# A change to a kernel

A Trainium2 kernel in raw Bass. Each change is traced through the code before it is run; then its result is given, and at the end why.

## The inputs

From the reference program:

~~~python
D_MODEL = 1024
BATCH = 1
SEQ = 256
DEPTH = 2
N_A = DEPTH // 2
N_B = DEPTH - N_A
D_FF = 2816
LRU_WIDTH = D_MODEL
LRU_BLOCKS = 4
LRU_BW = LRU_WIDTH // LRU_BLOCKS
CONV_W = 4
LRU_C = 8.0
N_HEADS = 16
HEAD_DIM = 64
D_ATTN = N_HEADS * HEAD_DIM
Q_BLOCK = 128
EPS = 1e-6
GRID_W = 64
CTX_LEN = 256
FOUR_GROUPS = 4
FOUR_GC = D_MODEL // 8
FOUR_WIDTH = FOUR_GROUPS * FOUR_GC
NA_HEADS = 8
NA_HEAD_DIM = D_MODEL // 16
NA_WIDTH = NA_HEADS * NA_HEAD_DIM
NA_WIN_ROWS = 8
NA_WIN_COLS = 16
POOL_SIZES = (2, 4, 8, 16)
POOL_GC = D_MODEL // len(POOL_SIZES)
MLP_HIDDEN = 4 * D_MODEL
N_MOD = 6
RMS_EPS = 1e-6
N_EVEN = (DEPTH + 1) // 2
N_ODD = DEPTH // 2
_drawn_inputs = setup_inputs
def setup_inputs(seed=0):
    out = dict(first_inputs(seed))
    for name, value in second_inputs(seed + 1).items():
        if name != "x":
            out[name + "_2"] = value
    return out
def setup_inputs(seed=0):
    import zlib
    import numpy as np
    out = dict(_drawn_inputs(seed))
    spreads = {}
    factors = {'ffn1_norm': 8.0,
     'mix_norm': 4.568,
     'a_b_r': 8.0,
     'a_b_i': 8.0,
     'kv_norm': 5.112,
     'k_norm': 8.0,
     'q_norm': 8.0,
     'ffn2_norm': 8.0,
     'norm1_g_2': 7.466,
     'norm2_g_2': 14.7,
     'q_norm_g_2': 24.853,
     'k_norm_g_2': 8.0,
     'rpb_2': 64.0,
     'pool_scale_2': 28.168}
    for name, (base, spread) in spreads.items():
        noise = np.random.default_rng([zlib.crc32(name.encode()), seed]).standard_normal(out[name].shape)
        drawn = base * np.exp(spread * noise) if base else spread * noise
        out[name] = __import__('jax').numpy.asarray(drawn.astype(out[name].dtype))
    for name, factor in factors.items():
        out[name] = (out[name] * factor).astype(out[name].dtype)
    return out
~~~

## The kernel

This version passes the check below. Parts that the changes do not touch are left out, as marked.

~~~python
from contextlib import ExitStack
import numpy as np
from concourse import bass, mybir
F32 = mybir.dt.float32
F32R = mybir.dt.float32r
ALU = mybir.AluOpType
ACT = mybir.ActivationFunctionType
AX_X = mybir.AxisListType.X
P = 128
D = 1024
T = 256
NC = D // P
# ... lines 13 to 28 left out
HOME = {"ffn0": range(0, 4), "ffn1": range(4, 8), "ffn2": range(8, 13), "ffn3": range(13, 18), "mlp0": range(18, 22),
        "mlp1": range(22, 24)}
CTX_GROUPS = [[0, 1], [4, 5]]
MODS_AT = {"ffn0": [0] * 6 + [1] * 16, "ffn1": [0] * 6 + [1] * 16, "ffn2": [0] * 4 + [1, 1, 2, 1, 2, 1] + [1] * 12,
           "ffn3": [0] * 4 + [1, 1, 2, 1, 2, 1] + [1] * 12, "mlp0": [0] * 6 + [2] * 8 + [0] * 2, "mlp1": [0] * 6 + [1] * 8 + [0] * 2}
ORDER = {}
for _name, _mods in MODS_AT.items():
# ... lines 36 to 38 left out
    for _j, _m in enumerate(_mods):
# ... lines 40 to 46 left out
PHASES = [("ffn0", 0), ("rec", 8), ("gates", 12), ("wout", 8), ("ffn1", 0),
          ("k", 8), ("v", 8), ("ffn2", 0), ("q", 8), ("wo", 8), ("ffn3", 0),
          ("k2", 4), ("f2", 4), ("q2", 4), ("v2", 4), ("four", 2), ("woe", 8), ("mlp0", 0), ("pool", 2), ("mlp1", 0)]
# ... lines 50 to 61 left out
for _name, _groups in HOME.items():
    _m = [n for n, (kind, _) in enumerate(ORDER[_name]) if kind == "mod"]
    for _i, _p in enumerate(_m):
        MOD_UNIT[AT[_name] + _p] = (_groups[_i // 4], _i % 4)
MOD_ACC, MOD_FREE = {}, {}
for _name, _groups in HOME.items():
    for _i, _g in enumerate(_groups):
# ... lines 69 to 74 left out
WHOLE = (AT["wout"], AT["wout"] + 1)
# ... lines 76 to 80 left out
COL = {n: NC * i for i, n in enumerate(SMALL)}
# ... lines 82 to 91 left out
TY = {n: NC * i for i, n in enumerate(["cond", "cond2", "negabs", "e", "den", "q", "q2", "poly", "sp4", "nsp4", "relu",
                                       "G1", "Gc", "G2", "H1", "H2", "Gp", "s", "na", "na_rest", "tok", "tok_scale", "s_third", "s_one", "brh", "bih", "kcol", "kh", "kh1", "kh2", "kh3",
                                       "ky", "ky1", "ky2", "ky3"])}
OPS = {n: i for i, n in enumerate("ffn0 mix0 y ffn1 kv ffn2 mix1 att ffn3 even mixed mlp0 pool mlp1".split())}
ACC = {n: i for i, n in enumerate("ffn0 rec gate wout ffn1 k v ffn2 q wo ffn3 k2 fq2 v2 woe mlp0 pool mlp1".split())}
RD = {n: i for i, n in enumerate("ffn0 rec gate wout ffn1 k v ffn2 wo ffn3 k2 fq2 v2 woe mlp0 pool mlp1".split())}
NORMS = "start ffn0 wout ffn1 ctx ffn2 wo ffn3 woe pool".split()
NRM = {n: i for i, n in enumerate(NORMS)}
NORM_BANK = {n: 0 for n in ("start", "wout", "ctx", "wo", "ffn3", "woe", "pool")}
PE_SUMS = ["ffn3"]
POOL_SUMS = {"ctx": 0}
# ... lines 103 to 108 stand in the diff
ATT_PUMP = [AT["wo"] + 4, AT["wo"] + 6] + [AT["ffn3"] + _g for _g in range(6)]
ATT_LO = [AT["wo"] + _n for _n in (2, 2, 3, 5, 7, 9, 11, 13)]
PLAIN = 4
WIDE = 9
TOKENS = MLS - 2
UP_BANK = [4, 5, 7, 6] + [4 + 2 * (_j % 2) for _j in range(PLAIN, FFS)]
NA_PUMP = [AT["woe"] + _n for _n in (4, 5, 6, 7, 8, 9, 9, 10)]
# ... lines 116 to 120 left out
TURN_AT = {"ffn0": 0, "ffn1": 1, "ffn2": 2, "ffn3": 3, "mlp0": 4, "mlp1": 5}
FF_TOKENS = FFS - 3
STEPS = {"ffn0": 0, "ffn1": FFS, "ffn2": 2 * FFS, "ffn3": 3 * FFS, "mlp0": 4 * FFS, "mlp1": 4 * FFS + MLS}
class Signals:
    def __init__(self, sem):
# ... lines 126 to 138 left out
        self.operand_hi = sem("operand_hi")
        self.operand_ready = sem("operand_ready")
        self.acc_ready = sem("acc_ready")
        self.acc_read = sem("acc_read")
# ... lines 143 to 148 left out
        self.root_ready = sem("root_ready")
        self.up_ready = sem("up_ready")
        self.up_scaled = sem("up_scaled")
        self.up_copied = sem("up_copied")
        self.both_full = sem("both_full")
# ... lines 154 to 159 stand in the diff
        self.gated = sem("gated")
        self.relu_done = sem("relu_done")
        self.shift_hi = sem("shift_hi")
        self.shift_lo = sem("shift_lo")
        self.hid_f32 = sem("hid_f32")
# ... lines 165 to 265 left out
def build(nc, stream, x_in, ctx_in, small, consts, late, poolmat, tab, out):
    with ExitStack() as es:
# ... lines 268 to 286 left out
        psum = es.enter_context(nc.psum_tensor("psum", [P, 8, 512], F32))
# ... lines 288 to 290 left out
        u_hif = u_t[:, 0:4 * NC * T].bitcast(F32).rearrange("p (k t) -> p k t", k=NC)[:, :, T:3 * T]
# ... lines 292 to 296 left out
        tok_home = {"ffn0": buf[2][:, :].rearrange("p (k t) -> p k t", k=4), "ffn1": buf[2][:, :].rearrange("p (k t) -> p k t", k=4), "ffn2": buf[3][:, :].rearrange("p (k t) -> p k t", k=4), "ffn3": buf[2][:, :].rearrange("p (k t) -> p k t", k=4),
                    "mlp0": buf[1][:, :].rearrange("p (k t) -> p k t", k=4), "mlp1": buf[1][:, :].rearrange("p (k t) -> p k t", k=4)}
# ... lines 299 to 329 left out
        def col(name, k=0, n=1):
            return prm[:, COL[name] + k:COL[name] + k + n]
# ... lines 332 to 337 left out
        def u_lo(k, t0=0, t1=None):
            t1 = t0 + T if t1 is None else t1
            at = 0 if t0 < T else 2 * T
            return u_all[:, k, at + t0:at + t1]
        def half(b):
            return slice(b * 512, (b + 1) * 512)
        def bank2(b):
            return psum[:, b, :].rearrange("p (k t) -> p k t", k=2)
        def over2(row):
            return row.unsqueeze(1).broadcast_to([P, 2, T])
        def sem(name):
            return es.enter_context(nc.semaphore(name))
        S = Signals(sem)
# ... lines 351 to 373 left out
        def _(pool):
# ... lines 375 to 404 left out
            for n, name in enumerate(NORMS):
                if name == "ffn0":
                    sum_groups("ffn0")
                if name == "ctx":
                    pool.wait_ge(S.acc_ready, 4 * ACC["wout"] + 4)
                    pool.dma_start(buf[3][:, :], ctx_in).then_inc(S.ctx_in, 16)
                    sum_groups("ffn1")
                if name == "woe":
                    sum_groups("ffn2")
                    sum_groups("ffn3")
                    pool.wait_ge(S.acc_ready, 4 * ACC["ffn3"] + 4)
# ... lines 416 to 419 left out
                if name == "pool":
                    pool.wait_ge(S.na_max, 16)
                    pool.dma_start(buf[2][:, :], poolmat).then_inc(S.poolmat_in, 16)
                    sum_groups("mlp0")
# ... lines 424 to 427 left out
        def _(act):
# ... lines 429 to 449 left out
                    split_hi(nxt[0])
                    nxt[0] += 1
            def x_updated(name, b):
                if name == "start":
                    act.wait_ge(S.x_front_in if b < 2 else S.x_rest_in, 16)
# ... lines 455 to 460 stand in the diff
                sc.activation(buf[4][:, half(b)], src[:, half(b)], ACT.Square).then_inc(S.sq_ready, 1)
            def root(name):
                act.wait_ge(S.ms_ready, NRM[name] + 1)
# ... lines 464 to 471 stand in the diff
                        square(NRM[name], x_t, b)
                pump_to(early - 1)
                if norm and name in ROOTS:
                    root(name)
            def norm_only(name, early=0):
                for b in range(4):
                    x_updated(name, b)
# ... lines 479 to 481 left out
            def normed_operand(n, shift):
                for k in range(NC):
                    act.wait_ge(S.full_ready, NC * n + k + 1)
                    sc.activation(u_hi[:, k, 0:T], ck(buf[3])[:, k, :], ACT.Identity, bias=shift(k))\
                      .then_inc(S.operand_hi, 1)
# ... lines 487 to 490 left out
            def swiglu(name):
# ... lines 492 to 505 left out
                for j in range(FFS - 2):
                    hidden(j, unit_at(name, "down", j) if j >= 2 else 0)
                    pump_to(c0 + RING + j if j < 2 else unit_at(name, "down", j))
                    if name == "ffn2" and CTX_FROM <= j < CTX_FROM + NC:
# ... lines 510 to 513 left out
                pump_to(end_of(name) + 3)
            def context_hi(k):
                act.wait_ge(S.ctx_full, k + 1)
                sc.activation(u_hi[:, k, T:2 * T], ck(buf[3])[:, k, :], ACT.Identity, bias=part(0, 0, k, 1))\
                  .then_inc(S.ctx_hi, 1)
            def shift_operand(l):
# ... lines 520 to 527 stand in the diff
                square(NRM[name], x_t, b)
            def sqrelu(name):
                c0, h0, m = AT[name], STEPS[name], int(name == "mlp1")
                assert nxt[0] == c0 + AHEAD + 2
                last = min(end_of(name) + 4, UNITS)
                def pumped(j):
# ... lines 534 to 562 left out
                for j in range(3, MLS):
# ... lines 564 to 574 left out
                    if name == "mlp0" and j == 8:
                        sc.activation(ps_hi, part(1, 0).unsqueeze(2).broadcast_to([P, NC, 2]), ACT.Copy)\
                          .then_inc(S.pool_shift_hi, 1)
            def first_hi(b):
                x_updated("start", b)
                for k in (2 * b, 2 * b + 1):
                    sc.activation(u_hi[:, k, 0:T], x[:, k, :], ACT.Identity, scale=col("ffn1_0", k))\
                      .then_inc(S.operand_hi, 1)
# ... lines 583 to 593 left out
            sc.activation(ty("cond", n=16), col("cond", n=16), ACT.Silu).then_inc(S.cond_silu, 1)
# ... lines 595 to 600 left out
            for b in range(4):
                act.wait_ge(S.acc_read, 4 * RD["rec"] + b + 1)
                for k in (2 * b, 2 * b + 1):
                    sc.activation(xc[:, k, :], pad[:, k, 0:T], ACT.Identity, bias=col("cb", k), scale=col("cw0", k))\
# ... lines 605 to 610 left out
            def r_gate(n):
# ... lines 612 to 614 left out
                for k in (2 * n, 2 * n + 1):
                    sc.activation(r[:, k, :], bank2(n)[:, k % 2, :], ACT.Tanh, bias=ty("brh", k), scale=0.5).then_inc(S.r_read, 1)
            def i_gate(n):
                act.wait_ge(S.i_ready, n + 1)
                for k in (2 * n, 2 * n + 1):
                    sc.activation(ig[:, k, :], bank2(n)[:, k % 2, :], ACT.Tanh, bias=ty("bih", k), scale=0.5).then_inc(S.i_read, 1)
# ... lines 621 to 633 left out
            def gelu(b):
                act.wait_ge(S.acc_read, 4 * RD["gate"] + b + 1)
                sc.activation(buf[1][:, half(b)], buf[1][:, half(b)], ACT.Gelu_apprx_tanh).then_inc(S.gelu_done, 1)
            def y_hi(b):
                act.wait_ge(S.lru_y, b + 1)
                sc.activation(u_hi[:, 2 * b:2 * b + 2, 0:T], ck(buf[1])[:, 2 * b:2 * b + 2, :], ACT.Copy)\
                  .then_inc(S.operand_hi, 4 if b == 1 else 2)
# ... lines 641 to 688 left out
            for b in range(4):
                act.wait_ge(S.acc_ready, 4 * ACC["k"] + b + 1)
# ... lines 691 to 694 left out
            for b in range(4):
                act.wait_ge(S.k_turned, b + 1)
                sc.activation(buf[1][:, half(b)], psum[:, b, :], ACT.Identity, scale=col("kg")).then_inc(S.k_out, 1)
# ... lines 698 to 708 left out
            def q_squares(h):
                for tt in range(2):
                    act.wait_ge(S.acc_ready, 4 * ACC["q"] + 2 * h + tt + 1)
# ... lines 712 to 718 left out
            def q_channels(h):
                for b in (2 * h, 2 * h + 1):
                    act.wait_ge(S.q_turned, b + 1)
                    sc.activation(buf[0][:, half(b)], psum[:, b, :], ACT.Identity, scale=col("qg")).then_inc(S.q_out, 1)
# ... lines 723 to 727 left out
            act.wait_ge(S.mod_summed, HOME["ffn2"][-1] + 1)
# ... lines 729 to 750 left out
            def attended_hi(g):
                act.wait_ge(S.o_ready, g + 1)
                sc.activation(u_hi[:, g, 0:T], psum[:, 5, T:2 * T], ACT.Copy).then_inc(S.operand_hi, 1)
# ... lines 754 to 779 left out
            for j in range(4):
                act.wait_ge(S.acc_ready, 4 * ACC["k2"] + j + 1)
# ... lines 782 to 786 left out
            for m in range(4):
                act.wait_ge(S.k2_turned, m + 1)
                sc.activation(buf[1][:, half(m)], psum[:, 4 + m, :], ACT.Identity, scale=col("kg2")).then_inc(S.k2_out, 1)
            pump_to(AT["v2"] + 2)
            for tt in range(2):
                act.wait_ge(S.acc_ready, 4 * ACC["fq2"] + tt + 1)
# ... lines 793 to 805 left out
            def four_hi(g):
                act.wait_ge(S.dft3, g + 1)
                sc.activation(u_hi[:, g, 0:T], psum[:, 7, 0:T], ACT.Copy).then_inc(S.operand_hi, 1)
            dft1_out(0)
            pump_to(AT["woe"])
            for b in range(2):
                act.wait_ge(S.acc_read, 4 * RD["fq2"] + 2 * b + 2)
# ... lines 813 to 829 left out
            for b in range(2):
                sc.activation(buf[0][:, half(2 + b)], psum[:, 4 + b, :], ACT.Identity, scale=col("qg2")).then_inc(S.q2_out, 1)
# ... lines 832 to 844 left out
            def na_hi(m):
                act.wait_ge(S.na_o, m + 1)
                sc.activation(u_hi[:, 4 + m, 0:T], bank2(7)[:, m % 2, :], ACT.Copy).then_inc(S.operand_hi, 1)
            na_exp(0)
            na_exp(1)
            for kt in range(2):
                act.wait_ge(S.acc_ready, 4 * ACC["v2"] + kt + 1)
# ... lines 852 to 863 left out
            pump_to(AT["mlp0"] + AHEAD - 1)
            act.wait_ge(S.acc_ready, 4 * ACC["woe"] + 1)
            shift_operand(0)
            for b in range(4):
                mlp_operand("woe", "G2", b)
            pump_to(AT["mlp0"] + AHEAD + 1)
            root("woe")
            sqrelu("mlp0")
# ... lines 872 to 875 left out
            for b in range(4):
                mlp_hi("mlp0", "H1", b)
# ... lines 878 to 896 left out
            for b in range(4):
                act.wait_ge(S.acc_read, 4 * RD["mlp1"] + b + 1)
                act.dma_start(out[:, half(b)], x_t[:, half(b)]).then_inc(S.out_done, 16)
        @block.vector
        def _(dve):
# ... lines 902 to 908 left out
            def split_lo(c):
# ... lines 910 to 918 left out
                ve.tensor_tensor(w_lo[:, u], raw[:, u], w_hi[:, u].bitcast(F32), ALU.subtract).then_inc(S.lo_ready, 1)
            macs = [0]
            def accumulate(acc, w, k, which):
                c = ty("cond", 2 * k + which)
# ... lines 923 to 962 left out
            def acc_ready(name, b):
                dve.wait_ge(S.acc_ready, 4 * ACC[name] + b + 1)
# ... lines 965 to 970 left out
            def rms(name):
                n = NRM[name]
                dve.wait_ge(S.ms_psum, n + 1)
                ve.tensor_scalar(ms[:, 0:T], psum[:, NORM_BANK.get(name, 7), 0:T], 1.0 / D, EPS, ALU.mult, ALU.add)\
                  .then_inc(S.ms_ready, 1)
                dve.wait_ge(S.ms_ready, n + 1)
# ... lines 977 to 984 stand in the diff
                                                      ALU.mult, ALU.add)
                    else:
                        for k in (2 * b, 2 * b + 1):
                            ins = ve.scalar_tensor_tensor(x[:, k, :], bank2(b)[:, k % 2, :], coef(k), x[:, k, :],
                                                          ALU.mult, ALU.add)
                    ins.then_inc(S.acc_read, 1)
            def gain_operand_lo(op, gain, first=0, end=NC):
                for k in range(first, end):
                    dve.wait_ge(S.operand_hi, NC * OPS[op] + k + 1)
                    ve.scalar_tensor_tensor(u_lo(k), x[:, k, :], col(gain, k), u_hif[:, k, 0:T],
                                            ALU.mult, ALU.subtract).then_inc(S.operand_ready, 1)
            def add_squares(name, b):
                dve.wait_ge(S.sq_ready, 4 * NRM[name] + b + 1)
                if b:
                    a = buf[4][:, half(0)]
                    link(ve.tensor_tensor(a, a, buf[4][:, half(b)], ALU.add))
# ... lines 1001 to 1017 stand in the diff
                    acc_ready(name, b)
                    ve.scalar_tensor_tensor(x_t[:, half(b)], psum[:, b, :], coef, x_t[:, half(b)], ALU.mult, ALU.add)\
                      .then_inc(S.acc_read, 1)
                def low(b):
                    for k in (2 * b, 2 * b + 1):
                        dve.wait_ge(S.operand_hi, NC * OPS[op] + k + 1)
                        ve.scalar_tensor_tensor(u_lo(k, t0), x[:, k, :], col(gain, k), u_hif[:, k, t0:t0 + T], ALU.mult, ALU.subtract)\
                          .then_inc(S.operand_ready, 1)
                update(0)
                update(1)
                low(0)
                update(2)
                update(3)
                for b in range(1, 4):
                    low(b)
                for b in range(4):
                    add_squares(name, b)
            def shift_operand(l):
# ... lines 1036 to 1043 stand in the diff
            def normed_operand(op, gain, shift):
                v = ck(buf[3])
                for b in range(5):
                    if b < 4:
                        for k in (2 * b, 2 * b + 1):
                            ve.scalar_tensor_tensor(v[:, k, :], x[:, k, :], gain(k), rstd[:, :], ALU.mult, ALU.mult)\
                              .then_inc(S.full_ready, 1)
                    if b:
                        for k in (2 * b - 2, 2 * b - 1):
                            dve.wait_ge(S.operand_hi, NC * OPS[op] + k + 1)
                            ve.scalar_tensor_tensor(u_lo(k), v[:, k, :], shift(k), u_hif[:, k, 0:T],
                                                    ALU.add, ALU.subtract).then_inc(S.operand_ready, 1)
# ... lines 1056 to 1069 left out
            def swiglu(name):
                c0, h0 = AT[name], STEPS[name]
                def hidden(j, between=0):
                    dve.wait_ge(S.up_ready, h0 + j + 1)
                    b, both = UP_BANK[j], t2.rearrange("p (k t) -> p k t", k=2)
                    if j < PLAIN:
                        ve.tensor_tensor(both, bank2(b), over2(rstd[:, :]), ALU.mult).then_inc(S.up_scaled, 1)
# ... lines 1077 to 1087 left out
                    ve.tensor_tensor(ff_lo[:, j % 4, :], h32[:, 0:T], ff_hif[:, j % 4, :], ALU.subtract)\
                      .then_inc(S.hid_ready, 1)
                for j in range(FFS - 2):
                    hidden(j, unit_at(name, "down", j) - 1 if j >= 3 else 0)
                    pump_to(c0 + RING + j if j < 2 else unit_at(name, "down", j) - 1)
                    if name == "ffn2" and CTX_FROM <= j <= CTX_FROM + NC:
# ... lines 1094 to 1100 left out
            def context_operand(k):
# ... lines 1102 to 1105 left out
                if k:
                    dve.wait_ge(S.ctx_hi, k)
                    ve.scalar_tensor_tensor(u_lo(k - 1, T), cx[:, k - 1, :], part(0, 0, k - 1, 1),
                                            u_hif[:, k - 1, T:2 * T], ALU.add, ALU.subtract).then_inc(S.ctx_lo, 1)
# ... lines 1110 to 1114 left out
            def scale_gain(dst, l, n, gain, c=0):
                link(ve.scalar_tensor_tensor(ty(dst, n=NC), part(l, n, c=c), 1.0, col(gain, n=NC), ALU.add, ALU.mult))
            def sqrelu(name):
                c0, h0, m = AT[name], STEPS[name], int(name == "mlp1")
                gain = "H2" if m else "G2"
                assert nxt[0] == c0 + (AHEAD + 2 if name == "mlp0" else AHEAD)
# ... lines 1121 to 1143 left out
                def low(j):
                    dve.wait_ge(S.hid_hi_ready, h0 + j + 1)
                    ve.tensor_tensor(hid_lo[:, j % 2, :], h32, hid_hif[:, j % 2, :], ALU.subtract).then_inc(S.hid_ready, 1)
                v = ck(buf[3])
                def both_full(k):
                    ve.scalar_tensor_tensor(v[:, k, :], x[:, k, :], ty(gain, k), rstd[:, :], ALU.mult, ALU.mult).then_inc(S.both_full, 1)
                def both_lo(k):
                    dve.wait_ge(S.both_hi, NC * m + k + 1)
                    ve.scalar_tensor_tensor(m_both[:, k, T:2 * T], v[:, k, :], part(m, 3, k), m_bothf[:, k, 0:T], ALU.add, ALU.subtract)\
# ... lines 1153 to 1157 left out
                low(0)
# ... lines 1159 to 1161 left out
                low(1)
# ... lines 1163 to 1166 left out
                low(2)
                pump_to(pumped(2))
                for j in range(3, MLS):
# ... lines 1170 to 1178 left out
                    low(j)
# ... lines 1180 to 1189 left out
                    if name == "mlp0" and j == 9:
                        dve.wait_ge(S.pool_shift_hi, 1)
                        ve.tensor_tensor(ps_lo, part(1, 0).unsqueeze(2).broadcast_to([P, NC, 2]), ps_hif, ALU.subtract).then_inc(S.pool_shift_lo, 1)
# ... lines 1193 to 1198 left out
            ve.tensor_scalar(ty("brh", n=NC), col("br", n=NC), 0.5, None, ALU.mult).then_inc(S.lam_ready, 1)
            ve.tensor_scalar(ty("bih", n=NC), col("bi", n=NC), 0.5, None, ALU.mult).then_inc(S.lam_ready, 1)
# ... lines 1201 to 1214 left out
            for b in range(4):
                acc_ready("rec", b)
                ve.tensor_tensor(pad[:, 2 * b:2 * b + 2, CONV - 1:], bank2(b), over2(rstd[:, :]), ALU.mult)\
                  .then_inc(S.acc_read, 1)
            xc = ck(buf[0])
            def xc_lo(b):
                dve.wait_ge(S.xc_hi, b + 1)
                ve.tensor_tensor(u_lo(slice(2 * b, 2 * b + 2), T), xc[:, 2 * b:2 * b + 2, :],
                                 u_hif[:, 2 * b:2 * b + 2, T:2 * T], ALU.subtract).then_inc(S.xc_lo, 1)
# ... lines 1224 to 1247 left out
            def read_gate(b):
                acc_ready("gate", b)
                ve.tensor_tensor(ck(buf[1])[:, 2 * b:2 * b + 2, :], bank2(4 + b), over2(rstd[:, :]), ALU.mult)\
                  .then_inc(S.acc_read, 1)
# ... lines 1252 to 1262 left out
            def y_lo(b):
                dve.wait_ge(S.operand_hi, NC * OPS["y"] + 2 * b + 2)
                ve.tensor_tensor(u_lo(slice(2 * b, 2 * b + 2)), ck(buf[1])[:, 2 * b:2 * b + 2, :],
                                 u_hif[:, 2 * b:2 * b + 2, 0:T], ALU.subtract).then_inc(S.operand_ready, 4 if b == 1 else 2)
# ... lines 1267 to 1331 left out
            for b in range(4):
                ve.tensor_tensor(by_heads(buf[0][:, half(b)]), by_heads(psum[:, b, :]),
                                 ty("ky", 8 * b, 8).unsqueeze(2).broadcast_to([P, 8, HD]), ALU.mult).then_inc(S.acc_read, 1)
            pump_to(AT["ffn2"] + AHEAD - 1)
            for b in range(4):
                acc_ready("v", b)
                ve.tensor_scalar(buf[2][:, half(b)], psum[:, 4 + b, :], ty("kcol", b // 2), None, ALU.mult).then_inc(S.acc_read, 1)
# ... lines 1339 to 1350 left out
            dve.wait_ge(S.ms_psum, NRM["ffn2"] + 1)
# ... lines 1352 to 1392 left out
            def weight_argument(g):
# ... lines 1394 to 1396 left out
                ve.tensor_tensor(z[:, :, T:STICK], z[:, :, T:STICK], bank2(5)[:, 0, :].rearrange("p (h c) -> p h c", h=2),
                                 ALU.subtract).then_inc(S.w_arg, 1)
            def attended_lo(g):
                dve.wait_ge(S.operand_hi, NC * OPS["att"] + g + 1)
                ve.tensor_tensor(u_lo(g), psum[:, 5, T:2 * T], u_hif[:, g, 0:T], ALU.subtract)\
                  .then_inc(S.operand_ready, 1)
# ... lines 1403 to 1440 left out
            scale_gain("G2", 0, 4, "n2_0")
            scale_gain("H1", 1, 1, "n1_1")
            link(ve.tensor_tensor(ty("Gp", n=NC), part(1, 2), col("pscale", n=NC), ALU.mult))
# ... lines 1444 to 1454 left out
            for j in range(4):
                ve.tensor_tensor(by_heads(buf[4][:, half(j)]), by_heads(psum[:, 4 + j, :]),
                                 ty("ky", 8 * j, 8).unsqueeze(2).broadcast_to([P, 8, HD]), ALU.mult).then_inc(S.acc_read, 1)
# ... lines 1458 to 1467 left out
            for b in range(2):
                acc_ready("fq2", 2 + b)
                ve.tensor_copy(buf[0][:, half(2 + b)], psum[:, 2 + b, :]).then_inc(S.acc_read, 2)
            pump_to(AT["woe"])
            def mixed_lo(g):
                dve.wait_ge(S.mixed_hi, g + 1)
                ve.tensor_tensor(hid_lo[:, g % 2, 0:T], psum[:, 6, 0:T], hid_hif[:, g % 2, 0:T], ALU.subtract)\
                  .then_inc(S.mixed_lo, 1)
            def four_lo(g):
                dve.wait_ge(S.operand_hi, NC * OPS["mixed"] + g + 1)
                ve.tensor_tensor(u_lo(g), psum[:, 7, 0:T], u_hif[:, g, 0:T], ALU.subtract)\
                  .then_inc(S.operand_ready, 1)
# ... lines 1480 to 1487 left out
            pump_to(AT["woe"] + 1)
# ... lines 1489 to 1495 left out
            pump_to(AT["woe"] + 2)
# ... lines 1497 to 1501 left out
            def na_scores(i):
# ... lines 1503 to 1511 left out
                ve.tensor_tensor_reduce(na_slots[i % 4].rearrange("p (k t) -> p k t", k=2), bank2(4 + hh), bias,
# ... lines 1513 to 1519 left out
            def na_lo(m):
                dve.wait_ge(S.operand_hi, NC * OPS["mixed"] + 4 + m + 1)
                ve.tensor_tensor(u_lo(4 + m), bank2(7)[:, m % 2, :], u_hif[:, 4 + m, 0:T],
                                 ALU.subtract).then_inc(S.operand_ready, 1)
            na_scores(0)
            na_scores(1)
            for p in range(8):
                na_normalise(2 * p)
                na_normalise(2 * p + 1)
                if p == 0:
                    for kt in range(2, 4):
                        acc_ready("v2", kt)
                        ve.tensor_copy(buf[3][:, half(kt)], psum[:, kt, :]).then_inc(S.acc_read, 2)
# ... lines 1533 to 1537 left out
                pump_to(NA_PUMP[p - 1] if p else AT["woe"] + 3)
                if p % 2 == 0 and p:
                    na_lo(p // 2 - 1)
            na_lo(3)
            pump_to(AT["mlp0"] + AHEAD - 1)
            shift_operand(0)
# ... lines 1544 to 1551 stand in the diff
            sqrelu("mlp0")
            modulation_in(HOME["mlp0"][-1])
            add_bias(1, 24, 40)
            dve.sem_inc(S.mod_biased, 1)
            scale_gain("H2", 1, 4, "n2_1")
# ... lines 1557 to 1563 left out
            for b in range(5):
                if b < 4:
                    update_x("mlp0", lambda k: part(0, 5, k), [b])
                if b:
                    mlp_operand("pool", "H1", b - 1)
# ... lines 1569 to 1580 left out
            def scale_z(g):
                dve.wait_ge(S.shift_copied, g // 2 + 1)
                for qt in range(2):
                    ins = ve.scalar_tensor_tensor(ck(buf[3])[:, 2 * g + qt, :], bank2(4 + g)[:, qt, :], tok_scale[:, qt:qt + 1],
# ... lines 1585 to 1592 left out
            mlp_operand("mlp1", "H2", 0)
            pool_x(1)
            scale_z(3)
            mlp_operand("mlp1", "H2", 1)
            pool_x(2)
            mlp_operand("mlp1", "H2", 2)
# ... lines 1599 to 1601 left out
            mlp_operand("mlp1", "H2", 3)
# ... lines 1603 to 1609 left out
        def _(pe):
# ... lines 1611 to 1613 left out
            def operand(name, k):
                pe.wait_ge(S.operand_ready, NC * OPS[name] + k + 1)
            def read(name, b):
                pe.wait_ge(S.acc_read, 4 * RD[name] + b + 1)
# ... lines 1618 to 1646 left out
            def all_k(c, i, dst, w=T):
                unit_ready(c, i)
                for k in range(NC):
                    hi, lo = (u_hi[:, k, 0:T], u_lo(k)) if w == T else (m_hi[:, k, 0:w], m_lo[:, k, 0:w])
                    ins = product(dst, c, k * P, hi, lo, k == 0, k == NC - 1)
                return ins
            def second_unit(c, dst):
                at = (c % RING) * UNIT
                pe.wait_ge(S.hi_ready, SPLIT[c])
                for k in range(NC):
# ... lines 1657 to 1661 left out
                    te.matmul(dst, w_hi[:, w], u_lo(k), start=False, stop=False, skip_group_check=True)
# ... lines 1663 to 1667 left out
            def by_chunk(c, op, dsts, done, w=T, shared=True, between=None):
                unit_ready(c + len(dsts) - 1)
                for k in range(NC):
                    operand(op, k)
                    hi, lo = (u_hi[:, k, 0:T], u_lo(k)) if w == T else (m_hi[:, k, 0:w], m_lo[:, k, 0:w])
# ... lines 1673 to 1681 left out
            def one_k(c, i, hi, lo, b0, first, last, free=None):
                unit_ready(c, i)
                for n in range(NC):
                    if free and n % 2 == 0:
                        free(n // 2)
                    ins = product(bank2(b0 + n // 2)[:, n % 2, :], c, n * P, hi, lo, first and n % 2 == 0, last)
                    if last and n % 2:
                        ins.then_inc(S.acc_ready, 1)
                return ins
            def project(name, op, b0, free=None, hooks={}, first=0, end=NC, unit0=None):
                for k in range(first, end):
                    operand(op, k)
                    one_k((AT[name] if unit0 is None else unit0) + k - first, 0, u_hi[:, k, 0:T], u_lo(k), b0, k == 0, k == NC - 1,
# ... lines 1695 to 1707 left out
            def up(c, i, j, bank, h0):
# ... lines 1709 to 1711 left out
                all_k(c + 1, i, bank2(bank)[:, 1, :]).then_inc(S.up_ready, 1)
# ... lines 1713 to 1800 left out
            def sqrelu(name, norm, between=None):
# ... lines 1802 to 1847 left out
                pe.wait_ge(S.shift_lo, 1 if name == "mlp0" else 2)
# ... lines 1849 to 1870 left out
            project("rec", "mix0", 0, lambda b: read("ffn0", b), hooks={2: lambda: norm_sum("ffn0")})
            pe.wait_ge(S.ms_ready, NRM["ffn0"] + 1)
            def gate_chunk(k, done):
                unit_ready(GATE_UNITS[k])
                for n in range(NC):
                    ins = product(bank2(4 + n // 2)[:, n % 2, :], GATE_UNITS[k], n * P, u_hi[:, k, 0:T], u_lo(k),
                                  k == 0 and n % 2 == 0, k == NC - 1, begins=done * (n == 0))
                    if k == NC - 1 and n % 2:
                        ins.then_inc(S.acc_ready, 1)
            def r_block(n, done):
                pe.wait_ge(S.xc_lo, n + 1)
                read("rec", n)
# ... lines 1883 to 1901 left out
            for n in range(NC):
                for k in (6, 7):
                    ins = product(bank2(4 + n // 2)[:, n % 2, :], GATE_UNITS[k], n * P, u_hi[:, k, 0:T], u_lo(k),
                                  False, k == NC - 1, begins=int(n == (0 if k == 6 else NC - 1)))
                if n % 2:
                    ins.then_inc(S.acc_ready, 1)
# ... lines 1908 to 1910 left out
            for k, c in enumerate(WHOLE):
                unit_ready(c)
                for n in range(NC):
                    ins = te.matmul(bank2(n // 2)[:, n % 2, :], whole[k][:, n * P:(n + 1) * P], ck(buf[1])[:, k, :],
                                    start=k == 0 and n % 2 == 0, stop=False, skip_group_check=True)
            project("wout", "y", 0, first=2, unit0=AT["wout"] + 2)
            swiglu("ffn1", "wout")
            def token_product(dst, c, at, k, tt, first, last, t0=0):
                w, t = slice((c % RING) * UNIT + at, (c % RING) * UNIT + at + 512), slice(t0 + tt * P, t0 + (tt + 1) * P)
# ... lines 1920 to 1924 left out
                return te.matmul(dst, u_lo(k, t.start, t.stop), w_hi[:, w], start=False, stop=last)
            def project_tokens(name, b0, free, hooks):
                for k in range(NC):
                    operand("kv", k)
                    unit_ready(AT[name] + k)
                    for b in range(4):
# ... lines 1931 to 1933 left out
                        if k == NC - 1:
                            ins.then_inc(S.acc_ready, 1)
                    if k in hooks:
                        hooks[k]()
            def scale_columns():
                pe.wait_ge(S.kv_scale, 1)
                for m, src in enumerate((rstd[:, 0:P], rstd[:, P:T], ms[:, 0:P], ms[:, P:T])):
# ... lines 1941 to 1943 left out
            def turn_keys():
                for b in range(4):
                    read("k", 2 if b < 2 else 3)
# ... lines 1947 to 1951 left out
            project_tokens("k", 0, lambda b: read("ffn1", b), {2: lambda: norm_sum("ffn1"), 5: scale_columns})
            pe.wait_ge(S.k_cols_read, 1)
            project_tokens("v", 4, lambda b: None, {4: turn_keys})
            read("v", 1)
            swiglu("ffn2", "ctx", lambda: read("v", 3))
            def q_unit(u, kks=(0, 1)):
                h, c = u // 4, AT["q"] + u
                unit_ready(c)
                for k in (2 * (u % 4) + kk for kk in kks):
                    operand("mix1", k)
                    for tt in range(2):
                        ins = token_product(psum[:, 2 * h + tt, :], c, (k % 2) * 512, k, tt, k == 0, k == NC - 1)
                        if k == NC - 1:
                            ins.then_inc(S.acc_ready, 1)
            def turn_queries(h):
                for b in range(2):
                    pe.wait_ge(S.q_scaled, 2 * h + 2)
                    for m in range(4):
                        chunk, tt = 2 * b + m // 2, m % 2
# ... lines 1971 to 1975 left out
            norm_sum("ffn2")
            q_unit(4)
            pe.wait_ge(S.ms_ready, NRM["ffn2"] + 1)
# ... lines 1979 to 1999 left out
            def sums_after(g):
# ... lines 2001 to 2004 left out
                te.matmul(bank2(4), tri, s[:, :, 0:T], start=True, stop=False, skip_group_check=True)
                te.matmul(bank2(4)[:, :, P:T], ones, s[:, :, T:STICK], start=False, stop=True, skip_group_check=True)
# ... lines 2007 to 2010 left out
            def attend(g):
                pe.wait_ge(S.w_ready, g + 1)
                for part_, (v0, at, end) in enumerate(((0, 0, T), (D, T, STICK))):
# ... lines 2014 to 2019 left out
            def out_products(k, blocks):
                c = AT["wo"] + k
                unit_ready(c)
                for n in blocks:
                    ins = product(bank2(n // 2)[:, n % 2, :], c, n * P, u_hi[:, k, 0:T], u_lo(k),
                                  k == 0 and n % 2 == 0, k == NC - 1)
                    if k == NC - 1 and n % 2:
                        ins.then_inc(S.acc_ready, 1)
# ... lines 2028 to 2055 left out
            for tt in range(2):
                for k in range(NC):
# ... lines 2058 to 2061 left out
                    ins = te.matmul(dst, u_lo(k, t.start, t.stop), w_hi[:, w], start=False, stop=k == NC - 1)
                    if tt == 0 and k == 3:
                        norm_sum("ffn3")
                ins.then_inc(S.acc_ready, 1)
            for k in range(NC):
                operand("even", k)
                for tt in range(2):
                    ins = token_product(psum[:, 6 + tt, :], AT["k2"] + k // 2, (k % 2) * 512, k, tt, k == 0, k == NC - 1)
                    if k == NC - 1:
                        ins.then_inc(S.acc_ready, 1)
            def turn_keys2():
                read("k2", 3)
# ... lines 2074 to 2129 left out
            for k in range(NC):
# ... lines 2131 to 2133 left out
                for tt in range(2):
                    ins = token_product(psum[:, tt, :], c, (k % 2) * 512, k, tt, k == 0, k == NC - 1)
                    if k == NC - 1:
                        ins.then_inc(S.acc_ready, 1)
                if k == 5:
                    turn_keys2()
            for k in range(NC):
# ... lines 2141 to 2143 left out
                for tt in range(2):
                    ins = token_product(psum[:, 2 + tt, :], c, (k % 2) * 512, k, tt, k == 0, k == NC - 1)
                    if k == NC - 1:
                        ins.then_inc(S.acc_ready, 1)
# ... lines 2148 to 2150 left out
            for k in range(NC):
# ... lines 2152 to 2154 left out
                for tt in range(4):
# ... lines 2156 to 2158 left out
                    if k == NC - 1:
                        ins.then_inc(S.acc_ready, 1)
# ... lines 2161 to 2202 left out
            def mix_products(k, blocks):
# ... lines 2204 to 2206 left out
                for n in blocks:
# ... lines 2208 to 2214 left out
                    if k == NC - 1 and n % 2:
                        ins.then_inc(S.acc_ready, 1)
# ... lines 2217 to 2262 left out
            def pool_tokens(g):
# ... lines 2264 to 2273 left out
                ins.then_inc(S.acc_ready, 1)
# ... lines 2275 to 2409 left out
~~~

## The check

Each version is built for the chip and then run in the instruction-level simulator with its race detector on. The run must end, and the outputs must be finite and agree with the reference within bounds. A version can fail by a data race, a semaphore race, a deadlock, NaN or inf, wrong values, a read of memory that it has not written, or a refusal by the build. The simulator fills memory that was never written with NaN and refuses most reads of bytes that still belong to an earlier tile.

## Change 1, to the kernel above

~~~diff
--- before.py
+++ after.py
@@ -103,6 +103,7 @@
 DVE_SUMS = {n: i for i, n in enumerate(n for n in NORMS if n not in PE_SUMS and n not in POOL_SUMS)}
 ROOTS = {n: i for i, n in enumerate(n for n in NORMS if n != "ffn2")}
 TS = T + 2
+FRONT = {n: i for i, n in enumerate(["wout", "ffn2", "woe", "pool"])}
 KCOL = 300
 POOL_REACH = [1, 2, 4, 8]
 CTX_FROM = 10
@@ -154,6 +155,7 @@
         self.both_hi = sem("both_hi")
         self.both_lo = sem("both_lo")
         self.tok_sums = sem("tok_sums")
+        self.front_updated = sem("front_updated")
         self.zeros_set = sem("zeros_set")
         self.sums_copied = sem("sums_copied")
         self.up_added = sem("up_added")
@@ -455,6 +457,11 @@
                     act.wait_ge(S.params_in, 16)
                 else:
                     act.wait_ge(S.acc_read, 4 * RD[name] + b + 1)
+            def column_updated(name, k):
+                if k == 0 and name in FRONT:
+                    act.wait_ge(S.front_updated, FRONT[name] + 1)
+                else:
+                    x_updated(name, k // 2)
             def square(n, src, b):
                 if b == 0 and n:
                     act.wait_ge(S.ms_psum, n)
@@ -464,8 +471,8 @@
                 sc.activation(root_t[:, 0:T], ms[:, 0:T], ACT.Sqrt).then_inc(S.root_ready, 1)
             def gain_operand(gain, name, norm=True, early=0, t0=0):
                 for b in range(4):
-                    x_updated(name, b)
                     for k in (2 * b, 2 * b + 1):
+                        column_updated(name, k)
                         sc.activation(u_hi[:, k, t0:t0 + T], x[:, k, :], ACT.Identity, scale=col(gain, k))\
                           .then_inc(S.operand_hi, 1)
                     if norm:
@@ -520,8 +527,8 @@
                 sc.activation(m_hi[:, :, T:TS], part(l, 3).unsqueeze(2).broadcast_to([P, NC, 2]), ACT.Copy)\
                   .then_inc(S.shift_hi, 1)
             def mlp_hi(name, gain, b):
-                x_updated(name, b)
                 for k in (2 * b, 2 * b + 1):
+                    column_updated(name, k)
                     sc.activation(m_hi[:, k, 0:T], x[:, k, :], ACT.Identity, scale=ty(gain, k)).then_inc(S.operand_hi, 1)
             def mlp_operand(name, gain, b):
                 mlp_hi(name, gain, b)
@@ -977,8 +984,16 @@
                 inverse(ms[:, 0:T], rstd[:, :])
                 dve.wait_ge(S.root_ready, ROOTS[name] + 1)
                 link(inverse_root(root_t[:, 0:T], rstd[:, :]))
+            def update_front(name, coef, k):
+                acc_ready(name, 0)
+                ve.scalar_tensor_tensor(x[:, k, :], bank2(0)[:, k, :], coef, x[:, k, :], ALU.mult, ALU.add)\
+                  .then_inc(S.acc_read if k else S.front_updated, 1)
             def update_x(name, coef=None, banks=range(4)):
                 for b in banks:
+                    if b == 0 and name in FRONT:
+                        update_front(name, coef(0), 0)
+                        update_front(name, coef(1), 1)
+                        continue
                     acc_ready(name, b)
                     if coef is None or isinstance(coef, float):
                         ins = ve.scalar_tensor_tensor(x_t[:, half(b)], psum[:, b, :], coef or 1.0, x_t[:, half(b)],
@@ -1001,17 +1016,23 @@
                 if b == 3:
                     ve.tensor_tensor(buf[4][:, 0:T], buf[4][:, 0:T], buf[4][:, T:2 * T], ALU.add).then_inc(S.ssq_ready, 1)
             def update_and_operand(name, op, gain, coef, t0=0):
+                def low(k):
+                    dve.wait_ge(S.operand_hi, NC * OPS[op] + k + 1)
+                    ve.scalar_tensor_tensor(u_lo(k, t0), x[:, k, :], col(gain, k), u_hif[:, k, t0:t0 + T], ALU.mult, ALU.subtract)\
+                      .then_inc(S.operand_ready, 1)
                 for b in range(5):
-                    if b < 4:
+                    if b == 0 and name in FRONT:
+                        update_front(name, coef, 0)
+                        update_front(name, coef, 1)
+                        low(0)
+                    elif b < 4:
                         acc_ready(name, b)
                         ve.scalar_tensor_tensor(x_t[:, half(b)], psum[:, b, :], coef, x_t[:, half(b)],
                                                 ALU.mult, ALU.add).then_inc(S.acc_read, 1)
                     if b:
                         for k in (2 * b - 2, 2 * b - 1):
-                            dve.wait_ge(S.operand_hi, NC * OPS[op] + k + 1)
-                            ve.scalar_tensor_tensor(u_lo(k, t0), x[:, k, :], col(gain, k),
-                                                    u_hif[:, k, t0:t0 + T], ALU.mult, ALU.subtract)\
-                              .then_inc(S.operand_ready, 1)
+                            if k or name not in FRONT:
+                                low(k)
                         add_squares(name, b - 1)
             def update_first(name, op, gain, coef, t0=0):
                 def update(b):
@@ -1036,8 +1057,8 @@
                 dve.wait_ge(S.shift_hi, l + 1)
                 ve.tensor_tensor(m_lo[:, :, T:TS], part(l, 3).unsqueeze(2).broadcast_to([P, NC, 2]),
                                  m_hif[:, :, T:TS], ALU.subtract).then_inc(S.shift_lo, 1)
-            def mlp_operand(op, gain, b):
-                for k in (2 * b, 2 * b + 1):
+            def mlp_operand(op, gain, b, which=(0, 1)):
+                for k in (2 * b + n for n in which):
                     dve.wait_ge(S.operand_hi, NC * OPS[op] + k + 1)
                     ve.scalar_tensor_tensor(m_lo[:, k, 0:T], x[:, k, :], ty(gain, k), m_hif[:, k, 0:T],
                                             ALU.mult, ALU.subtract).then_inc(S.operand_ready, 1)
@@ -1544,8 +1565,13 @@
             for b in range(5):
                 if b < 4:
                     update_x("woe", lambda k: part(0, 2, k), [b])
+                if b == 0:
+                    mlp_operand("mlp0", "G2", 0, (0,))
+                elif b == 1:
+                    mlp_operand("mlp0", "G2", 0, (1,))
+                else:
+                    mlp_operand("mlp0", "G2", b - 1)
                 if b:
-                    mlp_operand("mlp0", "G2", b - 1)
                     add_squares("woe", b - 1)
             pump_to(AT["mlp0"] + AHEAD + 1)
             rms("woe")
~~~

### Trace

1. Hunks in order.
- `FRONT` maps wout, ffn2, woe, pool to 0..3, and semaphore `front_updated` is added.
- ACT: `column_updated(name, k)` waits `front_updated` for k=0 of a FRONT name, otherwise `x_updated(name, k // 2)`. `gain_operand` (writes `u_hi`) and `mlp_hi` (writes `m_hi`) call it per column.
- DVE: `update_front` updates one 256-column half of bank 0. k=0 increments `front_updated`, k=1 increments `acc_read`. `update_x` uses it for b=0.
- `update_and_operand`: `low(0)` now comes after the two front updates and before the bank 1 update.
- DVE `mlp_operand` gains `which`; the woe loop writes `m_lo` column 0 before the bank 1 update.

2. Counts. Does `acc_read` still advance by one per bank? For b=0, k=0 goes to `front_updated` and k=1 adds one to `acc_read`, so all four banks still add four. `front_updated` is raised in program order wout, ffn2, woe, pool, giving 1, 2, 3, 4, and ACT waits for `FRONT[name] + 1`, the same values. Only DVE increments it, and it is never cleared. No ambiguous wait appears here.

3. Operand counts in `update_and_operand`. For a FRONT name, b=0 does front 0, front 1, low(0). b=1 updates bank 1, skips k=0, does low(1), then add_squares 0. b=2 does bank 2, low(2), low(3). b=4 does low(6), low(7). Total eight, in order 0..7. For a name outside FRONT, b=0 falls to `elif b < 4` and b=1 does both lows, as before. The woe loop gives columns 0; 1; 2,3; 4,5; 6,7: also eight in order.

4. Same-engine read after write. `low(0)` reads `x[:, 0, :]`, which DVE has just written. Its wait on `operand_hi` is met by an ACT instruction that waited on `front_updated`, so the write is complete. `low(1)` is covered through `acc_read`. The Trainium skill says DVE's drain alone does not make this safe, but semaphores stand here. `square` of half 0 follows the k=1 wait; the k=1 update is later in DVE's strict FIFO than the k=0 update, and the old callable branch of `update_x` likewise signalled two writes on its last instruction.

5. Deadlock. Can `low(0)` wait for something behind it on DVE? It needs ACT's column 0, which needs `front_updated`, raised two instructions earlier. ACT's square for b=0 waits for `ms_psum` of an earlier norm, after column 1, so it does not block column 0. No cycle is visible. Whether wout and ffn2 go through `update_and_operand`, and how `pool_x` updates, stands in lines left out. `update_x("woe", lambda k: part(0, 2, k), [b])` has a callable coefficient, so `coef(0)` is legal there.

6. Legality. `update_front` reads one PSUM tensor (`bank2(0)[:, k, :]`, 256 fp32) and one SBUF tensor and writes SBUF, all starting at partition 0. That is the shape already used in `update_x`.

7. Overwrites of operands. Does writing `u_lo(0)` earlier hit a PE read? Before, DVE had waited for `acc_ready` of bank 1; now only of bank 0. In `project`, k is the outer loop and `acc_ready` rises only at k=7, and the wout call starts at `first=2`, so column 0 of `u_lo` is not read in that loop; any read of it came ahead of that loop, before bank 0 was announced. For woe, m_lo's placement is left out; `shift_operand(0)` already writes the T:TS tail of every `m_lo` column after `acc_ready` woe + 1. Nothing printed shows an overlap with live bytes.

8. PSUM release. What did `operand_ready` for k=0 imply in the old order? DVE issued update bank 0, update bank 1, then low(0). Low(0)'s increment therefore followed completion of both reads, banks 0 and 1. In the new order it follows only the two halves of bank 0. Any PE write to bank 1 that is gated only by operand 0 loses its order.

9. wout into ffn1: `UP_BANK` starts 4, 5, 7, 6, so the first up products avoid banks 0 to 3. The opening lines of PE `swiglu` are left out. For mlp0 the destinations of the first chunk are left out too. No finding from those.

10. ffn2 into q. The printed PE code is `def q_unit(u, kks=(0, 1))` with `h, c = u // 4, AT["q"] + u`. For u=0: h=0, k=0; `unit_ready(c)`, then `operand("mix1", 0)`. Then for tt in 0, 1 it issues `token_product(psum[:, 2 * h + tt, :], c, ..., k == 0, ...)`, so tt=0 writes bank 0 and tt=1 writes all of bank 1, 512 fp32, with start. `q_unit` has no `read("ffn2", ...)`. Units 4 to 7 write banks 2 and 3; the printed `q_unit(4)` comes after `norm_sum("ffn2")`, which stands behind the whole update.

11. With ffn2 in FRONT and the update in `update_and_operand`, DVE does front(0), front(1), low(0) raising `operand_ready` to `NC*OPS["mix1"] + 1`, then `acc_ready("ffn2", 1)` and `scalar_tensor_tensor(x_t[:, half(1)], psum[:, 1, :], ...)`. PE is released by that increment and writes bank 1 at tt=1 while DVE still has to read `psum[:, 1, :]`. The wait meant for this, `acc_read >= 4*RD["ffn2"] + 2`, is not in `q_unit`. This is an unordered write against a read, and a same bank, same quadrant collision under the PSUM rules of the Trainium skill.

12. Could a preceding wait close it? The calls for units 0 to 3 stand among five left-out lines after the `turn_queries` head, which also hold the transposes' body. A `read("ffn2", 1)` there would close it, but the old order made that wait unnecessary, and the diff adds nothing on the PE side. The other closing order, bank 0 held until bank 1 is read, does not exist: bank 0's `acc_read` is raised before bank 1's update.

13. Other places. k=1 of q unit 0 needs low(1), which comes after the bank 1 update, but the k=0 product has already written bank 1. The pool order on DVE is unchanged except for the split of bank 0. The `mlp_operand` default `which=(0, 1)` keeps its old columns.

14. Weighing. Counts, operand order, the same-engine hazard and legality hold. The fault met first is expected at the start of q: the k=0 product into bank 1 against DVE's ffn2 update of that bank, since `operand_ready` for column 0 no longer covers it. What remains open is a left-out PE wait before unit 0. A data race is forecast.

Verdict before the run: it fails with a data race (chance of passing: 27 in 100).

### Result

The version failed with a data race.

~~~text
PsumBankConflict: PSUM bank conflict (core 0): PE WRITE(psum) and the earlier DVE READ(psum) both use PSUM bank 1, partitions 0-31, and nothing orders them: the earlier instruction is DVE instruction #862 and engine PE is only synchronized with DVE instructions through #861.
Prior Instruction I-4914 : DVE TensorScalarPtr wait:S[acc_ready]>=30 out=[dt.float32@x_set+512:[[2048, 128], [1, 512]]] in=[dt.float32@psum_set+512:[[4096, 128], [1, 512]], 0.5, dt.float32@x_set+512:[[2048, 128], [1, 512]]] op0=AluOpType.mult reverse0=False op1=AluOpType.add reverse1=False apply_transpose=False is_tensor_scalar_addr=False is_scalar_tensor_tensor=True is_tensor_tensor_scan=False negate_second_output=False  update:S[acc_read]++1
Current Instruction I-10996 :  PE Matmult out=[dt.float32@psum_set+512:[[4096, 128], [1, 512]]] in=[dt.float32r@w_hi_set+6144:[[8192, 128], [1, 512]], dt.float32r@u_set+384:[[8256, 128], [1, 128]]] start_tensor_calc=True stop_tensor_calc=False tile_size=(128, 128) tile_position=(0, 0) 
~~~

## Trying a fix

Steps 10 and 11 found this. `acc_ready>=30` is 4*7+2, the ffn2 update of bank 1 with coefficient 0.5; the PE line's `psum_set+512`, 512 wide with start set, is `q_unit(0)` at `k == 0`, `tt == 1`. That product needs its own `acc_read` wait.

~~~diff
--- before.py
+++ after.py
@@ -1987,4 +1987,6 @@
                     operand("mix1", k)
                     for tt in range(2):
+                        if k == 0 and tt:
+                            read("ffn2", 2 * h + 1)
                         ins = token_product(psum[:, 2 * h + tt, :], c, (k % 2) * 512, k, tt, k == 0, k == NC - 1)
                         if k == NC - 1:
~~~

For h=0 the wait is `acc_read >= 30`, raised by DVE's bank 1 update, so the write follows the read. DVE reaches that update without needing q, so no cycle appears. Later increments follow the counted ones on DVE. For h=1 the count 32 lies behind `norm_sum("ffn2")`. The main risk is a similar lost order in the left-out openings of `swiglu` or `sqrelu`, for wout or woe. Chance of passing: 80 in 100.

The patched version passed the check.

The run confirms that a wait on the bank 1 update orders q's first write to that bank; the patched version was not run on a chip. The patch cures the fault and keeps the change. It gives up part of the overlap: the `tt == 1` product of column 0 waits again, while the bank 0 product may still go early. For h=1 the wait likely adds no order, since `q_unit(4)` follows `norm_sum("ffn2")`, whose body is left out.

## Why change 1 failed

The deciding rule is on the Trainium skill's PSUM page: two engines on the same bank and quadrant need an ordering. Before the change, column 0's `operand_ready` increment followed both bank updates on DVE and so supplied it.

By that page a chip whose accesses overlap raises `PSUM_COLLISION` and the reader mostly gets wrong data, and an early write could also destroy the sum before DVE reads it, so this is real harm when the timing meets.

The trace in hindsight. Steps 8, 10 and 11 decided it, and they hold. Step 12 left open a wait among the left-out calls of units 0 to 3; the result settles that no wait there protects bank 1. Step 5 left open whether ffn2 goes through `update_and_operand`; that call is not printed, but the message's whole-bank update with the plain coefficient 0.5 fits it, while `update_x` would call `coef(0)` for ffn2. Steps 7 and 9 left the placement of `m_lo` and the first mlp0 destinations open; the patched version keeps both as they were, and the check met no fault there.

To carry over. When a producer signals one operand column earlier, list which other reads and writes its old increment also covered, and check that whatever the consumer touches after that first wait is still ordered after them, by a wait of its own or by an order that another wait already gives.
